# A change to a kernel

A Trainium2 kernel in raw Bass. Each change is traced through the code before it is run; then its result is given, and at the end why.

## The inputs

From the reference program:

~~~python
D_MODEL = 1024
BATCH = 1
SEQ = 256
DEPTH = 2
CTX_LEN = 256
GRID_W = 64
CHUNK = 128
BRANCH_W = 512
N_BRANCH = 3
N_HEADS_RWKV = 8
HEAD_DIM_RWKV = BRANCH_W // N_HEADS_RWKV
DECAY_LORA = 64
AAA_LORA = 64
MV_LORA = 32
GATE_LORA = 128
N_HEADS_RET = 4
HEAD_DIM_RET = BRANCH_W // N_HEADS_RET
N_HEADS_HGRN = 4
HEAD_DIM_HGRN = BRANCH_W // N_HEADS_HGRN
D_FF = 4 * D_MODEL
ROPE_BASE = 10000.0
NORM_EPS = 1e-6
RWKV_LN_EPS = 64e-5
L2_EPS = 1e-12
RWKV_SIZES = (BRANCH_W, BRANCH_W, BRANCH_W, DECAY_LORA, DECAY_LORA, AAA_LORA, AAA_LORA, GATE_LORA)
N_RWKV_IN = 3 * BRANCH_W + 2 * DECAY_LORA + 2 * AAA_LORA + GATE_LORA
N_RET_IN = 4 * BRANCH_W
N_HGRN_IN = 5 * BRANCH_W
N_GATE_IN = N_BRANCH * D_MODEL
N_IN = N_RWKV_IN + N_RET_IN + N_HGRN_IN + N_GATE_IN
kernel_name = 'hybrid_rwkv7_retnet_hgrn2_prefix_dit'
~~~

The reference program's inputs, by name, type and shape:

~~~text
x: float32 [1, 256, 1024]
c: float32 [1, 1024]
ctx: float32 [1, 256, 1024]
c_ctx: float32 [1024]
ada_w: float32 [2, 1024, 6144]
ada_b: float32 [2, 6144]
norm1_w: float32 [2, 1024]
norm2_w: float32 [2, 1024]
w_in: float32 [2, 1024, 9600]
rwkv_mu: float32 [2, 1920]
rwkv_w0: float32 [2, 2, 512]
rwkv_w_up: float32 [2, 2, 64, 512]
rwkv_a0: float32 [2, 2, 512]
rwkv_a_up: float32 [2, 2, 64, 512]
rwkv_g_up: float32 [2, 128, 512]
rwkv_k_k: float32 [2, 512]
rwkv_k_a: float32 [2, 512]
rwkv_r_k: float32 [2, 512]
rwkv_lnx_w: float32 [2, 512]
rwkv_lnx_b: float32 [2, 512]
rwkv_v0: float32 [1, 512]
rwkv_v_down: float32 [1, 1024, 32]
rwkv_v_up: float32 [1, 32, 512]
ret_decay: float32 [2, 2, 4]
hgrn_lb: float32 [2, 2, 512]
hgrn_norm_w: float32 [2, 512]
w_branch: float32 [2, 3, 512, 1024]
w_out: float32 [2, 1024, 1024]
mlp_w1: float32 [2, 1024, 4096]
mlp_w2: float32 [2, 4096, 1024]
final_norm_w: float32 [1024]
~~~

## The kernel

This version passes the check below. Parts that the changes do not touch are left out, as marked.

~~~python
import numpy as np
import concourse.bass as bass
import concourse.mybir as mybir
from contextlib import ExitStack
F32 = mybir.dt.float32
F32R = mybir.dt.float32r
U32 = mybir.dt.uint32
ALU = mybir.AluOpType
ACT = mybir.ActivationFunctionType
P = 128
D = 1024
KT = D // P
N = 512
NC = 256
L = 2
BW = 512
NT = BW // P
# ... lines 18 to 22 left out
SLOT = KT * P
RING = 6
# ... lines 25 to 30 stand in the diff
K_SCAN = 2048
K_EPS = 2560
# ... lines 33 to 43 left out
D_MOD, D_HMU, D_QMU, D_OMU, D_OMKA, D_WS1, D_WS2, D_LG, D_LOW, D_OML = (
# ... lines 45 to 47 left out
Y = [0, 2048, 4096]
# ... lines 49 to 54 left out
RW_D = [4096, 11776]
RW_SCR, RW_KK, RW_SQ, RW_KS, RW_VT = 19456, 21504, 22016, 22528, 23040
# ... lines 57 to 62 stand in the diff
WORK = 29440
COND = RW_W + 1536
# ... lines 65 to 107 left out
        self.sem, self.name, self.log, self.known, self.n = ctx.enter_context(nc.semaphore(name)), name, log, known, 0
    def step(self, key=None, by=1):
        self.n += by
        if key is not None:
            self.also(key)
        return by
# ... lines 114 to 116 left out
    def at(self, *key):
        if self.known is None:
            return 1
        name, n = self.known[key]
        assert name == self.name, (key, name, self.name)
        return n
class Banks:
    def __init__(self, psum, first, n, width, steps, known, loaded, held):
        self.psum, self.first, self.n, self.width, self.steps, self.known = psum, first, n, width, steps, known
        self.loaded, self.held, self.where, self.before = loaded, held, {}, []
        self.turn = 0
    def start_at(self, i):
        self.turn = i
# ... lines 130 to 133 left out
        self.before = sorted({self.held[i] for i in range(b, b + self.width) if i in self.held}, key=str)
# ... lines 135 to 139 left out
        drained = [self.known[("drained", *key)] for key in self.before]
        return [(self.steps[name].sem, n) for name, n in drained]
    def get(self, *key):
        b = self.first + self.where[key] * self.width
        return self.psum[:, 512 * b:512 * (b + self.width)]
def build_program(nc, known, wts, wsm, vec, con, rcon, xin, xscr, vscr, out):
    log = {}
    with ExitStack() as ctx:
# ... lines 148 to 156 left out
        vfirst = sb("v_first", [P, NT, N])
# ... lines 158 to 160 left out
        work = sb("work", [P, WORK])
        cond = work[:, COND:COND + CW * KT]
        psum = ctx.enter_context(nc.psum_tensor("psum", [P, 4096], F32))
        def same_place(of, name, shape, at=0):
# ... lines 165 to 178 left out
        big_filled, wide_filled = counter("big_filled"), counter("wide_filled")
        dense_filled = counter("dense_filled")
        vec_split, act_split = counter("vec_split"), counter("act_split")
        mid_filled, out_filled = counter("mid_filled"), counter("out_filled")
# ... lines 183 to 186 left out
        vec_rwkv, act_rwkv, pool_rwkv = counter("vec_rwkv"), counter("act_rwkv"), counter("pool_rwkv")
        vec_hgrn, act_hgrn, pool_hgrn = counter("vec_hgrn"), counter("act_hgrn"), counter("pool_hgrn")
# ... lines 189 to 198 left out
        def banks(first, n, width=1):
            return Banks(psum, first, n, width, steps, known, loaded_vectors, held)
        big, first, second = banks(0, 4), banks(0, 1), banks(1, 1)
        wide = banks(2, 1, 2)
        mid = banks(4, 2)
        outb = banks(6, 2)
# ... lines 205 to 211 left out
        split_at = {key: i for i, key in enumerate(splits)}
        def wk(off, n=N):
            return work[:, off:off + n]
        def chunks(off, n=64, at=0, step=64, m0=0):
            return work[:, off:off + M * step].rearrange("p (m t) -> p m t", t=step)[:, m0:, at:at + n]
        def kcol(off, n):
            return kc[:, off:off + n]
        def over_chunks(ap, n, m0=0):
            return ap.rearrange("p (a t) -> p a t", a=1).broadcast_to([P, M - m0, n])
        def pcol(l, name, i=0, n=1):
            o = l * NPL + COL[name] + i
            return par[:, o:o + n]
        def dcol(o, n=1):
            return der[:, o:o + n]
# ... lines 226 to 228 left out
        bones = kcol(K_BONE, P)
        eps = {"rms": kcol(K_EPS, 1), "ln": kcol(K_EPS + 1, 1), "l2": kcol(K_EPS + 2, 1)}
        segs = [(0, 0, NC), (1, NC, N)]
        def by_blocks(at, other, b, n, within=1):
# ... lines 233 to 258 left out
        def _(eng):
# ... lines 260 to 264 left out
            def split(*key):
                i, n = slot_at[key], split_at[key]
                eng.wait_ge(vec_split.sem, vec_split.at("weights split", n))
                return high[:, n % HIGHS, :], ring_r[:, i % RING, :]
# ... lines 269 to 275 left out
            def project(pool, filled, w, key, t0=0, tiles=range(KT)):
                if 0 in tiles:
                    pool.fill(*key)
                    for free in pool.freed():
                        eng.wait_ge(*free)
                ps = pool.get(*key)[:, 0:N - t0]
                for k in tiles:
                    last = rounded(ps, w, (normed_hi[:, k, t0:N], hT_r[:, k, t0:N]), k, k == 0, k == KT - 1)
                if KT - 1 in tiles:
                    last.then_inc(filled.sem, filled.step(key))
# ... lines 286 to 302 left out
            def sum_over(lhs, rhs, key, n=N):
                ps = big.fill(*key)
                for free in big.freed():
                    eng.wait_ge(*free)
                mm(ps[:, 0:n], lhs, rhs, start=True, stop=True).then_inc(big_filled.sem, big_filled.step(key))
# ... lines 308 to 355 left out
                eng.wait_ge(act_cond.sem, act_cond.at("drained", "ada rows", l_, g))
# ... lines 357 to 364 left out
            for l in range(L):
# ... lines 366 to 402 left out
                        eng.wait_ge(vec_ret.sem, vec_ret.at("drained", "rA", l, c, 2))
                        eng.wait_ge(act_ret.sem, act_ret.at("drained", "rv tile", l, 3))
# ... lines 405 to 421 left out
                def low_rank(c, d):
                    q = slice(64 * d, 64 * d + 64)
                    for j, n in enumerate(("zw", "za")):
                        ps = big.fill(n, l, c, d)
                        for free in big.freed():
                            eng.wait_ge(*free)
                        last = mm(ps, work[q, RW_W + 512 * j + P * c:RW_W + 512 * j + P * c + P],
                                  work[q, RW_SMALL + 512 * j:RW_SMALL + 512 * j + N], start=True, stop=True)
# ... lines 430 to 449 stand in the diff
                        for free in first.freed():
                            eng.wait_ge(*free)
                        last = mm(ps, wsm_up(work, wcol), work[0:32, RW_VD:RW_VD + N], start=True, stop=True)
                        last.then_inc(big_filled.sem, big_filled.step(("vgate", l, c)))
                    modulation("kk", l, c)
                    vsrc = (lambda q, m: vfirst[q, c, 64 * m:64 * m + 64]) if l == 0 else (
                        lambda q, m: work[q, RW_RKV + 1024 + 64 * m:RW_RKV + 1024 + 64 * m + 64])
# ... lines 457 to 493 left out
                        eng.wait_ge(vec_rwkv.sem, vec_rwkv.at("drained", "gk", l, c, d))
                        eng.wait_ge(act_rwkv.sem, act_rwkv.at("drained", "vT", l, c))
# ... lines 496 to 510 left out
                            eng.wait_ge(act_rwkv.sem, act_rwkv.at("drained", "Z", l, c, d, j))
# ... lines 512 to 526 left out
                    for d in range(2):
                        B = RW_D[d]
                        eng.wait_ge(vec_rwkv.sem, vec_rwkv.at("drained", "dR", l, c, d, 5))
# ... lines 530 to 532 left out
                        per_head(ps, 128, cell(B + RR), cell(B + YK, 128, 0, 128)).then_inc(wide_filled.sem, wide_filled.step(("uk", l, c, d)))
                    for d in range(2):
                        B = RW_D[d]
                        eng.wait_ge(act_rwkv.sem, act_rwkv.at("drained", "uk", l, c, d))
# ... lines 537 to 539 left out
                        per_head(ps, 64, cell(B + LT, 128, 64), cell(B + ABT), m0).then_inc(mid_filled.sem, mid_filled.step(("rr", l, c, d)))
                        ps = mid.fill("pt", l, c, d)
# ... lines 542 to 552 stand in the diff
                            if i < M - 1:
                                if i > 0:
                                    eng.wait_ge(vec_rwkv.sem, vec_rwkv.at("S", l, c, d, i))
                                if i == 1:
                                    eng.wait_ge(vec_rwkv.sem, vec_rwkv.at("drained", "pt", l, c, d))
# ... lines 558 to 572 left out
                                eng.wait_ge(vec_rwkv.sem, vec_rwkv.at("S", l, c, d, i))
# ... lines 574 to 577 left out
                                eng.wait_ge(vec_rwkv.sem, vec_rwkv.at("drained", "rr", l, c, d))
                            for h in range(2):
                                q = slice(64 * h, 64 * h + 64)
                                o = ps[q, 64 * m:64 * m + 64]
                                mm(o, work[q, RW_VT + 64 * m:RW_VT + 64 * m + 64],
                                   work[q, B + AKT + 64 * m:B + AKT + 64 * m + 64], start=True, stop=False)
                                last = mm(o, work[q, B + LT + 128 * m:B + LT + 128 * m + 64],
                                          work[q, B + ABT + 64 * m:B + ABT + 64 * m + 64], start=False, stop=(i == 0))
                                if i > 0:
                                    last = mm(o, work[q, B + YK + 64 * i:B + YK + 64 * i + 64],
                                              work[q, B + KR + 128 * m + 64:B + KR + 128 * m + 128],
# ... lines 589 to 605 stand in the diff
                    for free in mid.freed():
                        eng.wait_ge(*free)
# ... lines 608 to 642 left out
                    eng.wait_ge(act_hgrn.sem, act_hgrn.at("drained", "hl", l, h, 7))
                    eng.wait_ge(act_hgrn.sem, act_hgrn.at("drained", "hl", l, h, 8))
                    if h == 0:
                        eng.wait_ge(act_hgrn.sem, act_hgrn.at("drained", "hi tile", l, 3))
# ... lines 647 to 677 left out
                eng.wait_ge(act_hgrn.sem, act_hgrn.at("drained", "hf", l, 3, 3))
                for f in range(KT):
                    for b in range(3):
                        gate = split("ga", l, f, b)
# ... lines 682 to 733 left out
        def _(eng):
            tt, ts, stt, cp = (nc.vector.tensor_tensor, nc.vector.tensor_scalar, nc.vector.scalar_tensor_tensor,
                               nc.vector.tensor_copy)
            def drain_diag(l, h):
                eng.wait_ge(pool_hgrn.sem, pool_hgrn.at("scores clear", l, h))
                eng.wait_ge(mid_filled.sem, mid_filled.at("hd", l, h))
                msk = kc[:, K_ID:K_ID + P].bitcast(U32).rearrange("p (a t) -> p a t", a=1).broadcast_to([P, 2, P])
# ... lines 741 to 745 left out
                        vec_hgrn.sem, vec_hgrn.step(("drained", "hd", l, h) if half else None))
# ... lines 747 to 775 left out
                eng.wait_ge(act_norm.sem, act_norm.at("rms", l, which))
# ... lines 777 to 803 left out
            def weights_low(upto):
                while split_low[0] < upto:
                    n = split_low[0]
                    split_low[0] += 1
                    i = slot_at[splits[n]]
                    o = slice(0, slot_size(splits[n]))
                    eng.wait_ge(weights[i % RING].sem, 16 * (i // RING + 1))
                    eng.wait_ge(act_split.sem, act_split.at("weights high", n))
                    tt(ring_r[:, i % RING, o], ring[:, i % RING, o], high[:, n % HIGHS, o].bitcast(F32), ALU.subtract).then_inc(
                        vec_split.sem, vec_split.step(("weights split", n)))
                    eng.wait_ge(vec_split.sem, vec_split.n)
# ... lines 815 to 843 left out
            def modulation_columns(l_, g):
                eng.wait_ge(out_filled.sem, out_filled.at("ada columns", l_, g))
                ps = side.get("ada columns", l_, g)[:, 0:32].rearrange("p (j i s) -> p i j s", j=4, s=2)
                bias = pcol(l_, "adab", 16 * g, 16).rearrange("p (i j s) -> p i j s", j=4, s=1).broadcast_to([P, 4, 4, 2])
                dst = mods[l_][:, 16 * g:16 * g + 16, :].rearrange("p (i j) s -> p i j s", j=4)
                tt(dst, ps, bias, ALU.add).then_inc(vec_cond.sem, vec_cond.step(("drained", "ada columns", l_, g)))
# ... lines 850 to 862 left out
                ts(dcol(D_OMKA, 4), pcol(l, "ka", 0, 4), -1.0, 1.0, ALU.mult, ALU.add).then_inc(vec_cond.sem, vec_cond.step())
# ... lines 864 to 868 left out
            for l in range(L):
# ... lines 870 to 888 left out
                            eng.wait_ge(act_ret.sem, act_ret.at("drained", n, l, c))
# ... lines 890 to 933 left out
                                        wk(S + 128 - 128 * i, 256), ALU.mult).then_inc(vec_ret.sem, vec_ret.step(("drained", "rA", l, c, 2) if i else None))
# ... lines 935 to 947 left out
                        eng.wait_ge(act_ret.sem, act_ret.at("drained", "rg", l, c))
# ... lines 949 to 951 left out
                def mix(i, dst, key):
                    eng.wait_ge(act_rwkv.sem, act_rwkv.at("raw", l, i))
                    raw = RW_SCR
                    ctx = wants_context(l, i)
                    grid = wk(raw + 258, 396).rearrange("p (r t) -> p r t", t=66)
                    sides = wk(raw + 1166, NC)
                    tt(sides.rearrange("p (r t) -> p r t", t=GRID), grid[:, 1:5, 0:64], grid[:, 1:5, 2:66], ALU.add).then_inc(
                        vec_rwkv.sem, vec_rwkv.step())
                    eng.wait_ge(vec_rwkv.sem, vec_rwkv.n)
                    eng.wait_ge(act_rwkv.sem, act_rwkv.at("own part", l, i))
                    stt(dst[:, NC:N], sides, dcol(D_QMU + i), dst[:, NC:N], ALU.mult, ALU.add).then_inc(vec_rwkv.sem, vec_rwkv.step())
                    eng.wait_ge(vec_rwkv.sem, vec_rwkv.n)
                    eng.wait_ge(pool_rwkv.sem, pool_rwkv.at("neighbours", l, i))
                    if ctx:
                        stt(dst[:, 0:NC], wk(raw + 654, NC), dcol(D_HMU + i), dst[:, 0:NC], ALU.mult, ALU.add).then_inc(vec_rwkv.sem, vec_rwkv.step())
                        eng.wait_ge(vec_rwkv.sem, vec_rwkv.n)
                    stt(dst[:, NC:N], wk(raw + 654 + NC, NC), dcol(D_QMU + i), dst[:, NC:N], ALU.mult, ALU.add).then_inc(vec_rwkv.sem, vec_rwkv.step(key))
                    eng.wait_ge(vec_rwkv.sem, vec_rwkv.n)
                eng.wait_ge(x_saved.sem, x_saved.at("x saved", l))
                eng.wait_ge(loaded_masks.sem, loaded_masks.at("masks"))
                weights_low(split_at["small", l, 2] + 1)
                for j in range(3):
                    mix(12 + j, wk(RW_SMALL + 512 * j), ("mixed", l, 12 + j))
                    weights_low(min(split_at["small", l, j] + HIGHS, split_at["rw", l, 0, 2]) + 1)
                if l > 0:
                    weights_low(min(split_at["small", l, 3] + HIGHS, split_at["rw", l, 0, 2]) + 1)
# ... lines 978 to 996 stand in the diff
                    for d in range(2):
                        B = RW_D[d]
                        eng.wait_ge(act_rwkv.sem, act_rwkv.at("decays", l, c, d))
                        tt(wk(B + BT), wk(B + BT), wk(B + ABT), ALU.mult).then_inc(vec_rwkv.sem, vec_rwkv.step())
# ... lines 1001 to 1023 stand in the diff
                    for d in range(2):
                        B = RW_D[d]
                        kk3, W3 = chunks(RW_KK), chunks(B + WW)
# ... lines 1027 to 1030 left out
                        tt(chunks(B + KR, 64, 64, 128, m0), chunks(RW_RKV, m0=m0), chunks(B + WW)[:, m0:, :], ALU.mult).then_inc(
                            vec_rwkv.sem, vec_rwkv.step(("prepared", l, c, d)))
                        eng.wait_ge(vec_rwkv.sem, vec_rwkv.n)
                    def values():
                        mix(8 + c, vv, ("mixed", l, 8 + c))
                        if l == 0:
# ... lines 1037 to 1049 stand in the diff
                        eng.wait_ge(mid_filled.sem, mid_filled.at("tb", l, c, d))
                        tt(chunks(B + BT), chunks(B + LT), over_chunks(kcol(K_LEV, 64), 64), ALU.mult).then_inc(vec_rwkv.sem, vec_rwkv.step(("level", l, c, d, 0)))
                        eng.wait_ge(vec_rwkv.sem, vec_rwkv.n)
                        tt(chunks(B + RR), ident64(kc), chunks(B + BT), ALU.subtract).then_inc(vec_rwkv.sem, vec_rwkv.step(("R first", l, c, d)))
                        eng.wait_ge(vec_rwkv.sem, vec_rwkv.n)
                        vec_rwkv.also(("T transposed", l, c, d, 0))
                        nc.vector.transpose(wk(B + TT), wk(B + RR)).then_inc(vec_rwkv.sem, vec_rwkv.step(("T", l, c, d, 0)))
# ... lines 1057 to 1063 left out
                        tt(chunks(B + ABT, m0=m0), ps[:, m0:, 64:128], over_chunks(kcol(K_INCL + 64 * d, 64), 64, m0), ALU.mult).then_inc(vec_rwkv.sem, vec_rwkv.step(("drained", "gb", l, c, d)))
# ... lines 1065 to 1073 left out
                        tt(chunks(B + AKT, m0=m0), ps[:, m0:, 64:128], over_chunks(kcol(K_INCL + 64 * d, 64), 64, m0), ALU.mult).then_inc(vec_rwkv.sem, vec_rwkv.step(("drained", "gk", l, c, d)))
# ... lines 1075 to 1083 left out
                            tt(wk(B + o), wk(B + o), mid.get(n, l, c, d, j), ALU.subtract).then_inc(vec_rwkv.sem, vec_rwkv.step(("drained", n, l, c, d, j)))
# ... lines 1085 to 1105 left out
                                    ALU.add).then_inc(vec_rwkv.sem, vec_rwkv.step(("drained", "pt", l, c, d)))
                        eng.wait_ge(vec_rwkv.sem, vec_rwkv.n)
                    for i in range(M - 1):
                        for d in range(2):
                            B = RW_D[d]
                            m = chain_order(d)[i]
                            e = 64 * m + (63 if d == 0 else 0)
                            eng.wait_ge(mid_filled.sem, mid_filled.at("dS", l, c, d, i))
                            ts(wk(B + YK + 64 * (i + 1), 64), mid.get("dS", l, c, d, i)[:, 0:64],
# ... lines 1115 to 1145 stand in the diff
                        weights_low(split_at["hf" if h[0] < 4 else "hi", l, *(h if h[0] < 4 else h[1:])] + HIGHS)
                    if what == "P" and h[0] < 4 and h[1] == 2 and i == 1:
                        h = h[0]
                        eng.wait_ge(act_hgrn.sem, act_hgrn.at("hq silu", l, h))
                        for dd in range(2):
                            tt(wk(HG_Q_of(dd, h))[:, lo:N], wk(HG_T + 512 * (h % 2))[:, lo:N], wk(HG_F + 2048 * dd + 512 * h)[:, lo:N],
                               ALU.mult).then_inc(vec_hgrn.sem, vec_hgrn.step(("hq ready", l, h) if dd else None))
# ... lines 1153 to 1155 left out
                    elif what == "S":
# ... lines 1157 to 1166 left out
                        if j < 7:
                            diag = scores_diag(work, h)
                            for half in range(lo // NC, 2):
                                msk = kc[:, K_HLEV + 128 * j:K_HLEV + 128 * j + 128].bitcast(U32) \
# ... lines 1171 to 1200 left out
                for f in range(KT):
                    mg = wk(MG + 512 * f)[:, t0:t1]
                    weights_low(split_at["ga", l, f, 2] + HIGHS)
                    for b in range(3):
                        eng.wait_ge(dense_filled.sem, dense_filled.at("br", l, f, b))
                        eng.wait_ge(act_merge.sem, act_merge.at("drained", "ga", l, f, b))
                        sg = work[:, MG_T + 512 * ((3 * f + b) % 3):MG_T + 512 * ((3 * f + b) % 3) + n]
# ... lines 1208 to 1237 left out
                            vec_mlp.sem, vec_mlp.step(("drained", "m1", l, f)))
# ... lines 1239 to 1255 left out
        def _(eng):
# ... lines 1257 to 1263 left out
            def rsqrt(done, dst, ps, scale, e, key, drained):
                act(dst, ps, ACT.Ln, bias=eps[e], scale=scale).then_inc(done.sem, done.step(drained))
                eng.wait_ge(done.sem, done.n)
                act(dst, dst, ACT.Exp, scale=-0.5).then_inc(done.sem, done.step(key))
                eng.wait_ge(done.sem, done.n)
# ... lines 1269 to 1292 left out
                        eng.wait_ge(vec_merge.sem, vec_merge.at("drained", "ot", l, k))
# ... lines 1294 to 1296 left out
                        eng.wait_ge(vec_mlp.sem, vec_mlp.at("drained", "m2", before, k))
# ... lines 1298 to 1302 left out
            def norm(l, which):
# ... lines 1304 to 1316 left out
                for k in range(KT):
# ... lines 1318 to 1320 left out
                    for i, (sg, u0, u1) in enumerate(parts):
                        last = i == len(parts) - 1
                        if k < 2:
                            act(normed_hi[:, k, u0:u1], work[:, o + u0 - t0:o + u1 - t0], ACT.Identity,
                                bias=mods[l][:, sh + k, sg:sg + 1], scale=dcol(ws + 2 * k + sg)).then_inc(
                                    act_norm.sem, act_norm.step(("normed high", l, which, k) if last else None))
                            eng.wait_ge(act_norm.sem, act_norm.n)
                        act(hT[:, k, u0:u1], work[:, o + u0 - t0:o + u1 - t0], ACT.Identity,
                                     bias=mods[l][:, sh + k, sg:sg + 1], scale=dcol(ws + 2 * k + sg)).then_inc(act_norm.sem, act_norm.step(("h tile", l, which, k) if last else None))
# ... lines 1330 to 1341 left out
                    act_cond.sem, act_cond.step(("drained", "ada rows", l_, g)))
# ... lines 1343 to 1353 left out
            for l in range(L):
# ... lines 1355 to 1372 left out
                    act(wk(RT_V + 512 * i), dense.get("rv tile", l, i), ACT.Copy).then_inc(act_ret.sem, act_ret.step(("drained", "rv tile", l, i)))
# ... lines 1374 to 1387 left out
                                    act_ret.sem, act_ret.step(("drained", n, l, c) if to.start else None))
# ... lines 1389 to 1419 left out
                        eng.wait_ge(vec_rwkv.sem, vec_rwkv.at("mixed", l, last_mixed[0]))
# ... lines 1421 to 1444 left out
                eng.wait_ge(vec_rwkv.sem, vec_rwkv.at("mixed", l, 12))
                act(wk(RW_SMALL), wk(RW_SMALL), ACT.Tanh).then_inc(act_rwkv.sem, act_rwkv.step())
                eng.wait_ge(act_rwkv.sem, act_rwkv.n)
                eng.wait_ge(vec_rwkv.sem, vec_rwkv.at("mixed", l, 14))
                act(wk(RW_SMALL + 1024)[:, lo:N], wk(RW_SMALL + 1024)[:, lo:N], ACT.Sigmoid).then_inc(act_rwkv.sem, act_rwkv.step(("small ready", l)))
                eng.wait_ge(act_rwkv.sem, act_rwkv.n)
                for c in range(NT):
# ... lines 1452 to 1465 stand in the diff
                    def decays(c):
# ... lines 1467 to 1481 stand in the diff
                        decays(c)
                    eng.wait_ge(big_filled.sem, big_filled.at("kk norm", l, c))
                    rsqrt(act_rwkv, wk(RW_SQ), big.get("kk norm", l, c), 1.0, "l2", ("kk rms", l, c), ("drained", "kk norm", l, c))
                    eng.wait_ge(vec_rwkv.sem, vec_rwkv.at("kk ready", l, c))
                    for d in range(2):
# ... lines 1487 to 1500 stand in the diff
                            eng.wait_ge(mid_filled.sem, mid_filled.at(n, l, c, d))
                            act(dst, mid.get(n, l, c, d).rearrange("p (m t) -> p m t", t=64), ACT.Copy).then_inc(act_rwkv.sem, act_rwkv.step(("drained", n, l, c, d)))
# ... lines 1503 to 1510 left out
                                     ACT.Copy).then_inc(act_rwkv.sem, act_rwkv.step(("drained", "mv", l, c, d)))
# ... lines 1512 to 1522 left out
                    for d in range(2):
                        B = RW_D[d]
                        eng.wait_ge(wide_filled.sem, wide_filled.at("uk", l, c, d))
                        act(wk(B + LT, 1024), wide.get("uk", l, c, d), ACT.Copy, scale=-1.0).then_inc(act_rwkv.sem, act_rwkv.step(("drained", "uk", l, c, d)))
                        eng.wait_ge(act_rwkv.sem, act_rwkv.n)
                    weights_high(split_at["rw", l, c, 2] + 4)
                    if c < NT - 1:
                        tables(SIGMOID)
# ... lines 1531 to 1542 stand in the diff
                    om, low = dcol(D_OML + 8 * l + 4 * dd + h), dcol(D_LOW + 8 * l + 4 * dd + h)
                    act(F, F, ACT.Identity, bias=low, scale=om).then_inc(act_hgrn.sem, act_hgrn.step(("forget", l, h, dd)))
                    eng.wait_ge(act_hgrn.sem, act_hgrn.n)
                    act(K, K, ACT.Copy, scale=om).then_inc(act_hgrn.sem, act_hgrn.step(("keys", l, h, dd)))
                    eng.wait_ge(act_hgrn.sem, act_hgrn.n)
                eng.wait_ge(vec_rwkv.sem, vec_rwkv.at("drained", "O", l, 3, 1))
                if l == 0:
                    eng.dma_start(vscr, vfirst[:, :, :]).then_inc(v_saved.sem, v_saved.step(("v first saved",), 16))
# ... lines 1551 to 1560 left out
                                act(wk(HG_V + 512 * i), dense.get("hi tile", l, i), ACT.Copy).then_inc(act_hgrn.sem, act_hgrn.step(("drained", "hi tile", l, i)))
# ... lines 1562 to 1570 left out
                            act(K, ps, ACT.Sigmoid, scale=-1.0).then_inc(act_hgrn.sem, act_hgrn.step(("drained", "hf", l, h, dd)))
# ... lines 1572 to 1679 left out
        def _(eng):
            tt = nc.gpsimd.tensor_tensor
            eng.wait_ge(loaded_constants.sem, loaded_constants.at("constants"))
            for l in range(L):
# ... lines 1684 to 1698 left out
                def pads(c):
                    nc.gpsimd.memset(wk(RW_SCR, 654), 0.0).then_inc(pool_rwkv.sem, pool_rwkv.step(("pads rwkv", l, c)))
                    eng.wait_ge(pool_rwkv.sem, pool_rwkv.n)
                def neighbours(i):
                    eng.wait_ge(act_rwkv.sem, act_rwkv.at("raw", l, i))
                    S = RW_SCR + 654
                    if wants_context(l, i):
                        tt(wk(S, NC), wk(RW_SCR, NC), wk(RW_SCR + 2, NC), ALU.add).then_inc(pool_rwkv.sem, pool_rwkv.step())
                        eng.wait_ge(pool_rwkv.sem, pool_rwkv.n)
                    grid = wk(RW_SCR + 258, 396).rearrange("p (r t) -> p r t", t=66)
                    s3 = wk(S + NC, NC).rearrange("p (r t) -> p r t", t=GRID)
                    tt(s3, grid[:, 0:4, 1:65], grid[:, 2:6, 1:65], ALU.add).then_inc(pool_rwkv.sem, pool_rwkv.step(("neighbours", l, i)))
                    eng.wait_ge(pool_rwkv.sem, pool_rwkv.n)
                eng.wait_ge(vec_ret.sem, vec_ret.at("ret y", l, 3))
                eng.wait_ge(loaded_masks.sem, loaded_masks.at("masks"))
# ... lines 1714 to 1724 stand in the diff
                        B = RW_D[d]
                        tt(wk(B + BT), wk(B + BT), wk(RW_KK), ALU.mult).then_inc(pool_rwkv.sem, pool_rwkv.step(("b ready", l, c, d)))
                        eng.wait_ge(pool_rwkv.sem, pool_rwkv.n)
                    neighbours(8 + c)
                    for j in range(1, 6):
                        for d in range(2):
# ... lines 1731 to 1734 left out
                            elif j == 2:
                                eng.wait_ge(vec_rwkv.sem, vec_rwkv.at("R first", l, c, d))
                            else:
                                eng.wait_ge(mid_filled.sem, mid_filled.at("Z", l, c, d, j - 2))
# ... lines 1739 to 1750 stand in the diff
                    eng.wait_ge(pool_hgrn.sem, pool_hgrn.n)
                for what, h, i in hgrn_order():
# ... lines 1753 to 1864 left out
def lay_out(inp):
# ... lines 1866 to 1869 left out
    rw = np.cumsum([0, BW, BW, BW, 128, 128, 128])
# ... lines 1871 to 1951 left out
~~~

## The check

Each version is built for the chip and then run in the instruction-level simulator with its race detector on. The run must end, and the outputs must be finite and agree with the reference within bounds. A version can fail by a data race, a semaphore race, a deadlock, NaN or inf, wrong values, a read of memory that it has not written, or a refusal by the build. The simulator fills memory that was never written with NaN and refuses most reads of bytes that still belong to an earlier tile.

## Change 1, to the kernel above

~~~diff
--- before.py
+++ after.py
@@ -25,6 +25,7 @@
 HIGHS = 4
 AHEAD = 3
 DECAY = float(np.exp(-0.5))
+KEY_TILES = {1: (0, 1), 2: (2, 3), 3: (4, 5), 4: (6, 7)}
 K_ID, K_ONE, K_BONE, K_CENTRE = 0, 128, 256, 384
 K_STRICT, K_INCL, K_LEV = 512, 640, 768
 K_HLEV = 1152
@@ -57,6 +58,9 @@
 RW_RKV, RW_SMALL, RW_W, RW_VD = 23552, 25088, 26624, 28928
 (KR, BT, KTI, LT, TT, ABT, MT, AKT, RR, YK, BTT, KTT, WW) = (
     0, 1024, 1536, 2048, 2560, 3072, 3584, 4096, 4608, 5120, 6144, 6656, 7168)
+OUT_Y, OUT_SQ, OUT_RMS, OUT_BONUS = [
+    3 * [RW_D[0] + of] + [RW_SCR + 512 * i] for i, of in enumerate((AKT, BTT, KTT, MT))]
+V_GATE, V_STEP = RW_D[1] + RR, RW_D[1] + TT
 HG_F, HG_Q, HG_K, HG_A, HG_V, HG_T = 6144, 10240, 14336, 18432, 24576, 26624
 GATE_HI, MG_HI, MG, Y_HI, MG_T = 6144, 10240, 14336, 18432, 24576
 HID_HI, HID_LO, NORMED_HI, HID_T = 0, 10240, 14336, 18432
@@ -430,20 +434,16 @@
                         last.then_inc(big_filled.sem, big_filled.step((n, l, c, d)))
                 for c in range(NT):
                     wcol = slice(P * c, P * c + P)
-                    project(big, big_filled, split("rw", l, c, 1), ("rkv", l, c, 1))
-                    project(big, big_filled, split("rw", l, c, 0), ("rkv", l, c, 0), lo)
                     if c == 0:
+                        project(big, big_filled, split("rw", l, c, 1), ("rkv", l, c, 1))
+                        project(big, big_filled, split("rw", l, c, 0), ("rkv", l, c, 0), lo)
                         eng.wait_ge(act_rwkv.sem, act_rwkv.at("small ready", l))
                         for d in range(2):
                             low_rank(c, d)
-                    ahead_of_sum = 0 if c == 0 else 2 if l == 0 else 5
-                    values_slot = split("rw", l, c, 2)
-                    if ahead_of_sum:
-                        project(second, big_filled, values_slot, ("rkv", l, c, 2), 0, range(ahead_of_sum))
                     eng.wait_ge(pool_rwkv.sem, pool_rwkv.at("kk squared", l, c))
-                    big.start_at(2)
+                    big.start_at(2 if c == 0 else 0)
                     sum_over(bones, wk(RW_SQ), ("kk norm", l, c))
-                    project(second, big_filled, values_slot, ("rkv", l, c, 2), 0, range(ahead_of_sum, KT))
+                    project(second, big_filled, split("rw", l, c, 2), ("rkv", l, c, 2))
                     if l > 0:
                         eng.wait_ge(act_rwkv.sem, act_rwkv.at("drained", "small", l, 3))
                         ps = first.fill("vgate", l, c)
@@ -542,11 +542,18 @@
                         for free in mid.freed():
                             eng.wait_ge(*free)
                         per_head(ps, 64, cell(B + LT, 128, 64), cell(B + BTT)).then_inc(mid_filled.sem, mid_filled.step(("pt", l, c, d)))
+                    if c < NT - 1:
+                        big.start_at(1)
+                        low_rank(c + 1, 0)
+                        low_rank(c + 1, 1)
+                        next_keys = split("rw", l, c + 1, 1)
                     for d in range(2):
                         outb.fill("O", l, c, d)
                         for free in outb.freed():
                             eng.wait_ge(*free)
                     for i in range(M):
+                        if c < NT - 1 and i in KEY_TILES:
+                            project(big, big_filled, next_keys, ("rkv", l, c + 1, 1), 0, KEY_TILES[i])
                         for d in range(2):
                             B = RW_D[d]
                             m = chain_order(d)[i]
@@ -589,17 +596,17 @@
                                               start=False, stop=True)
                             if i == M - 1:
                                 last.then_inc(out_filled.sem, out_filled.step(("O", l, c, d)))
-                    big.start_at(0)
                     if c < NT - 1:
-                        low_rank(c + 1, 0)
-                    if c < NT - 1:
-                        low_rank(c + 1, 1)
+                        big.start_at(0)
+                        project(big, big_filled, split("rw", l, c + 1, 0), ("rkv", l, c + 1, 0), lo)
+                    big.start_at(2)
                     eng.wait_ge(vec_rwkv.sem, vec_rwkv.at("bonus terms", l, c))
                     sum_over(bones, wk(RW_KS)[:, lo:N], ("bonus", l, c), w)
-                    eng.wait_ge(pool_rwkv.sem, pool_rwkv.at("centred squared", l, c))
-                    sum_over(bones, wk(RW_SCR + 512)[:, lo:N], ("var", l, c), w)
                     sum_over(work[:, RW_W + 1024 + P * c:RW_W + 1024 + P * c + P], wk(RW_SMALL + 1024)[:, lo:N],
                              ("gate", l, c), w)
+                    eng.wait_ge(pool_rwkv.sem, pool_rwkv.at("centred squared", l, c))
+                    big.start_at(1)
+                    sum_over(bones, wk(OUT_SQ[c])[:, lo:N], ("var", l, c), w)
                 def hdiag(h):
                     eng.wait_ge(vec_hgrn.sem, vec_hgrn.at("hq ready", l, h))
                     ps = mid.fill("hd", l, h)
@@ -978,19 +985,18 @@
                 else:
                     modulation_columns(0, 1)
                 ks = wk(RW_KS)[:, lo:N]
-                def low_rank_parts(c):
-                    for d in range(2):
-                        eng.wait_ge(act_rwkv.sem, act_rwkv.at("decay sigmoid", l, c, d))
-                        G, sg, msk = wk(RW_D[d] + LT), wk(RW_D[d] + WW), kcol(K_SCAN, N)
-                        if d == 1:
-                            G, sg = G[:, ::-1], sg[:, ::-1]
-                        nc.vector.tensor_tensor_scan(G, msk, sg, 0.0, ALU.mult, ALU.add).then_inc(vec_rwkv.sem, vec_rwkv.step(("decay sums", l, c, d)))
-                        eng.wait_ge(vec_rwkv.sem, vec_rwkv.n)
-                    for d in range(2):
-                        B = RW_D[d]
-                        eng.wait_ge(act_rwkv.sem, act_rwkv.at("a sigmoid", l, c, d))
-                        ts(wk(B + KTI), wk(B + BT), pcol(l, "ka", c), dcol(D_OMKA + c), ALU.mult, ALU.add).then_inc(vec_rwkv.sem, vec_rwkv.step())
-                        eng.wait_ge(vec_rwkv.sem, vec_rwkv.n)
+                def decay_sums(c, d):
+                    eng.wait_ge(act_rwkv.sem, act_rwkv.at("decay sigmoid", l, c, d))
+                    G, sg, msk = wk(RW_D[d] + RR), wk(RW_D[d] + KTI), kcol(K_SCAN, N)
+                    if d == 1:
+                        G, sg = G[:, ::-1], sg[:, ::-1]
+                    nc.vector.tensor_tensor_scan(G, msk, sg, 0.0, ALU.mult, ALU.add).then_inc(vec_rwkv.sem, vec_rwkv.step(("decay sums", l, c, d)))
+                    eng.wait_ge(vec_rwkv.sem, vec_rwkv.n)
+                def replacement_rates(c, d):
+                    B = RW_D[d]
+                    eng.wait_ge(act_rwkv.sem, act_rwkv.at("a sigmoid", l, c, d))
+                    ts(wk(B + KTI), wk(B + BT), pcol(l, "ka", c), dcol(D_OMKA + c), ALU.mult, ALU.add).then_inc(vec_rwkv.sem, vec_rwkv.step())
+                    eng.wait_ge(vec_rwkv.sem, vec_rwkv.n)
                 def decayed(c):
                     tt(ks, wk(RW_D[0] + KTI)[:, lo:N], wk(RW_D[1] + KTI)[:, lo:N], ALU.add).then_inc(vec_rwkv.sem, vec_rwkv.step())
                     eng.wait_ge(vec_rwkv.sem, vec_rwkv.n)
@@ -1001,23 +1007,26 @@
                         eng.wait_ge(vec_rwkv.sem, vec_rwkv.n)
                         tt(wk(B + KTI), wk(B + KTI), wk(B + ABT), ALU.mult).then_inc(vec_rwkv.sem, vec_rwkv.step())
                         eng.wait_ge(vec_rwkv.sem, vec_rwkv.n)
-                for c in range(NT):
-                    r, k = wk(RW_RKV), wk(RW_RKV + 512)
-                    vv = vfirst[:, c, :] if l == 0 else wk(RW_RKV + 1024)
+                r, k = wk(RW_RKV), wk(RW_RKV + 512)
+                def keys_mixed(c):
                     mix(4 + c, k, ("mixed", l, 4 + c))
                     ts(wk(RW_KK), k, pcol(l, "kk", c), None, ALU.mult).then_inc(vec_rwkv.sem, vec_rwkv.step(("kk raw", l, c)))
                     eng.wait_ge(vec_rwkv.sem, vec_rwkv.n)
+                for c in range(NT):
+                    vv = vfirst[:, c, :] if l == 0 else wk(RW_RKV + 1024)
                     if c == 0:
+                        keys_mixed(c)
                         mix(c, r, ("mixed", l, c))
-                        low_rank_parts(0)
+                        for d in range(2):
+                            decay_sums(0, d)
+                        for d in range(2):
+                            replacement_rates(0, d)
                         decayed(0)
                     for d in range(2):
                         B = RW_D[d]
                         tt(wk(B + KTI), wk(B + KTI), k, ALU.mult).then_inc(vec_rwkv.sem, vec_rwkv.step())
                         eng.wait_ge(vec_rwkv.sem, vec_rwkv.n)
                     weights_low(split_at["rw", l, c, 2] + 1)
-                    if c > 0:
-                        mix(c, r, ("mixed", l, c))
                     eng.wait_ge(act_rwkv.sem, act_rwkv.at("kk rms", l, c))
                     tt(wk(RW_KK), wk(RW_KK), wk(RW_SQ), ALU.mult).then_inc(vec_rwkv.sem, vec_rwkv.step(("kk ready", l, c)))
                     eng.wait_ge(vec_rwkv.sem, vec_rwkv.n)
@@ -1037,13 +1046,13 @@
                             vec_rwkv.also(("v ready", l, c))
                             return
                         eng.wait_ge(v_back.sem, v_back.at("v first back"))
-                        tt(wk(RW_SCR + 512), vfirst[:, c, :], vv, ALU.subtract).then_inc(vec_rwkv.sem, vec_rwkv.step())
+                        tt(wk(V_STEP), vfirst[:, c, :], vv, ALU.subtract).then_inc(vec_rwkv.sem, vec_rwkv.step())
                         eng.wait_ge(vec_rwkv.sem, vec_rwkv.n)
                     def values_gated():
                         eng.wait_ge(act_rwkv.sem, act_rwkv.at("vgate sigmoid", l, c))
-                        tt(wk(RW_SCR + 512), wk(RW_SCR + 512), wk(RW_SCR), ALU.mult).then_inc(vec_rwkv.sem, vec_rwkv.step())
+                        tt(wk(V_STEP), wk(V_STEP), wk(V_GATE), ALU.mult).then_inc(vec_rwkv.sem, vec_rwkv.step())
                         eng.wait_ge(vec_rwkv.sem, vec_rwkv.n)
-                        tt(vv, vv, wk(RW_SCR + 512), ALU.add).then_inc(vec_rwkv.sem, vec_rwkv.step(("v ready", l, c)))
+                        tt(vv, vv, wk(V_STEP), ALU.add).then_inc(vec_rwkv.sem, vec_rwkv.step(("v ready", l, c)))
                         eng.wait_ge(vec_rwkv.sem, vec_rwkv.n)
                     def first_level(d):
                         B = RW_D[d]
@@ -1115,31 +1124,40 @@
                                         work[:, B + WW + e:B + WW + e + 1], None, ALU.mult).then_inc(vec_rwkv.sem, vec_rwkv.step(("S", l, c, d, i + 1)))
                             eng.wait_ge(vec_rwkv.sem, vec_rwkv.n)
                             vec_rwkv.also(("drained", "dS", l, c, d, i))
+                        if c < NT - 1:
+                            if i == 1:
+                                weights_low(split_at["rw", l, c, 2] + 4)
+                            if i in (2, 3):
+                                decay_sums(c + 1, i - 2)
+                            if i == 4:
+                                replacement_rates(c + 1, 0)
+                                replacement_rates(c + 1, 1)
+                    if c < NT - 1:
+                        keys_mixed(c + 1)
                     eng.wait_ge(out_filled.sem, out_filled.at("O", l, c, 0))
-                    cp(wk(RW_SCR)[:, lo:N], outb.get("O", l, c, 0)[:, lo:N]).then_inc(vec_rwkv.sem, vec_rwkv.step(("drained", "O", l, c, 0)))
+                    cp(wk(OUT_Y[c])[:, lo:N], outb.get("O", l, c, 0)[:, lo:N]).then_inc(vec_rwkv.sem, vec_rwkv.step(("drained", "O", l, c, 0)))
                     eng.wait_ge(vec_rwkv.sem, vec_rwkv.n)
                     eng.wait_ge(out_filled.sem, out_filled.at("O", l, c, 1))
-                    tt(wk(RW_SCR)[:, lo:N], wk(RW_SCR)[:, lo:N], outb.get("O", l, c, 1)[:, lo:N], ALU.add).then_inc(vec_rwkv.sem, vec_rwkv.step(("drained", "O", l, c, 1)))
+                    tt(wk(OUT_Y[c])[:, lo:N], wk(OUT_Y[c])[:, lo:N], outb.get("O", l, c, 1)[:, lo:N], ALU.add).then_inc(vec_rwkv.sem, vec_rwkv.step(("drained", "O", l, c, 1)))
                     eng.wait_ge(vec_rwkv.sem, vec_rwkv.n)
                     vec_rwkv.also(("centred", l, c))
+                    eng.wait_ge(big_filled.sem, big_filled.at("bonus", l, c))
+                    tt(wk(OUT_BONUS[c])[:, lo:N], big.get("bonus", l, c)[:, 0:w], vv[:, lo:N], ALU.mult).then_inc(vec_rwkv.sem, vec_rwkv.step(("drained", "bonus", l, c)))
+                    eng.wait_ge(vec_rwkv.sem, vec_rwkv.n)
                     if c < NT - 1:
-                        low_rank_parts(c + 1)
-                    eng.wait_ge(big_filled.sem, big_filled.at("bonus", l, c))
-                    tt(wk(RW_SCR + 1536)[:, lo:N], big.get("bonus", l, c)[:, 0:w], vv[:, lo:N], ALU.mult).then_inc(vec_rwkv.sem, vec_rwkv.step(("drained", "bonus", l, c)))
+                        mix(c + 1, r, ("mixed", l, c + 1))
+                        decayed(c + 1)
+                    eng.wait_ge(act_rwkv.sem, act_rwkv.at("rwkv rms", l, c))
+                    tt(wk(OUT_Y[c])[:, lo:N], wk(OUT_Y[c])[:, lo:N], wk(OUT_RMS[c])[:, lo:N], ALU.mult).then_inc(vec_rwkv.sem, vec_rwkv.step())
                     eng.wait_ge(vec_rwkv.sem, vec_rwkv.n)
-                    eng.wait_ge(act_rwkv.sem, act_rwkv.at("rwkv rms", l, c))
-                    tt(wk(RW_SCR)[:, lo:N], wk(RW_SCR)[:, lo:N], wk(RW_SCR + 1024)[:, lo:N], ALU.mult).then_inc(vec_rwkv.sem, vec_rwkv.step())
+                    ts(wk(OUT_Y[c])[:, lo:N], wk(OUT_Y[c])[:, lo:N], pcol(l, "lnw", c), pcol(l, "lnb", c), ALU.mult, ALU.add).then_inc(vec_rwkv.sem, vec_rwkv.step())
                     eng.wait_ge(vec_rwkv.sem, vec_rwkv.n)
-                    ts(wk(RW_SCR)[:, lo:N], wk(RW_SCR)[:, lo:N], pcol(l, "lnw", c), pcol(l, "lnb", c), ALU.mult, ALU.add).then_inc(vec_rwkv.sem, vec_rwkv.step())
-                    eng.wait_ge(vec_rwkv.sem, vec_rwkv.n)
-                    tt(wk(RW_SCR)[:, lo:N], wk(RW_SCR)[:, lo:N], wk(RW_SCR + 1536)[:, lo:N], ALU.add).then_inc(vec_rwkv.sem, vec_rwkv.step())
+                    tt(wk(OUT_Y[c])[:, lo:N], wk(OUT_Y[c])[:, lo:N], wk(OUT_BONUS[c])[:, lo:N], ALU.add).then_inc(vec_rwkv.sem, vec_rwkv.step())
                     eng.wait_ge(vec_rwkv.sem, vec_rwkv.n)
                     eng.wait_ge(big_filled.sem, big_filled.at("gate", l, c))
-                    tt(wk(Y[0] + 512 * c)[:, lo:N], wk(RW_SCR)[:, lo:N], big.get("gate", l, c)[:, 0:w], ALU.mult).then_inc(vec_rwkv.sem, vec_rwkv.step(("drained", "gate", l, c)))
+                    tt(wk(Y[0] + 512 * c)[:, lo:N], wk(OUT_Y[c])[:, lo:N], big.get("gate", l, c)[:, 0:w], ALU.mult).then_inc(vec_rwkv.sem, vec_rwkv.step(("drained", "gate", l, c)))
                     eng.wait_ge(vec_rwkv.sem, vec_rwkv.n)
-                    if c < NT - 1:
-                        decayed(c + 1)
-                    else:
+                    if c == NT - 1:
                         weights_low(split_at["rw", l, c, 2] + 4)
                 for what, h, i in hgrn_order():
                     if what == "P" and i == 1:
@@ -1452,14 +1470,14 @@
                     def low_rank(c, d):
                         B = RW_D[d]
                         eng.wait_ge(big_filled.sem, big_filled.at("zw", l, c, d))
-                        act(wk(B + WW), big.get("zw", l, c, d), ACT.Sigmoid, bias=pcol(l, "w0", 4 * d + c)).then_inc(act_rwkv.sem, act_rwkv.step(("drained", "zw", l, c, d)))
+                        act(wk(B + KTI), big.get("zw", l, c, d), ACT.Sigmoid, bias=pcol(l, "w0", 4 * d + c)).then_inc(act_rwkv.sem, act_rwkv.step(("drained", "zw", l, c, d)))
                         eng.wait_ge(act_rwkv.sem, act_rwkv.n)
                         act_rwkv.also(("decay sigmoid", l, c, d))
                         eng.wait_ge(big_filled.sem, big_filled.at("za", l, c, d))
                         act(wk(B + BT), big.get("za", l, c, d), ACT.Sigmoid, bias=pcol(l, "a0", 4 * d + c)).then_inc(act_rwkv.sem, act_rwkv.step(("drained", "za", l, c, d)))
                         eng.wait_ge(act_rwkv.sem, act_rwkv.n)
                         act_rwkv.also(("a sigmoid", l, c, d))
-                    def project(j):
+                    def project(c, j):
                         eng.wait_ge(big_filled.sem, big_filled.at("rkv", l, c, j))
                         dst = vfirst[:, c, :] if j == 2 and l == 0 else wk(RW_RKV + 512 * j)
                         raw(4 * j + c, dst, (second if j == 2 else big).get("rkv", l, c, j), ("drained", "rkv", l, c, j))
@@ -1467,15 +1485,13 @@
                         for d in range(2):
                             B = RW_D[d]
                             eng.wait_ge(vec_rwkv.sem, vec_rwkv.at("decay sums", l, c, d))
-                            act(wk(B + WW), wk(B + LT), ACT.Exp, scale=-DECAY).then_inc(act_rwkv.sem, act_rwkv.step())
+                            act(wk(B + WW), wk(B + RR), ACT.Exp, scale=-DECAY).then_inc(act_rwkv.sem, act_rwkv.step())
                             eng.wait_ge(act_rwkv.sem, act_rwkv.n)
-                            act(wk(B + ABT), wk(B + LT), ACT.Exp, scale=DECAY).then_inc(act_rwkv.sem, act_rwkv.step(("decays", l, c, d)))
+                            act(wk(B + ABT), wk(B + RR), ACT.Exp, scale=DECAY).then_inc(act_rwkv.sem, act_rwkv.step(("decays", l, c, d)))
                             eng.wait_ge(act_rwkv.sem, act_rwkv.n)
-                    if c > 0:
-                        eng.wait_ge(pool_rwkv.sem, pool_rwkv.at("pads rwkv", l, c - 1))
-                    project(1)
-                    project(0)
                     if c == 0:
+                        project(c, 1)
+                        project(c, 0)
                         low_rank(c, 0)
                         low_rank(c, 1)
                         tables(LOG_EXP)
@@ -1487,14 +1503,13 @@
                         e = 0 if d == 0 else 63
                         act(chunks(RW_D[d] + KR, 1, e, 128), chunks(RW_KK, 1, e), ACT.Copy).then_inc(act_rwkv.sem, act_rwkv.step(("edges", l, c, d)))
                         eng.wait_ge(act_rwkv.sem, act_rwkv.n)
-                    project(2)
+                    project(c, 2)
                     for d in range(2):
                         B = RW_D[d]
                         for n, dst in (("tkk", chunks(B + YK, 64, 64, 128)), ("tb", chunks(B + BTT)), ("tk", chunks(B + KTT))):
                             if l > 0 and d == 1 and n == "tkk":
-                                eng.wait_ge(vec_rwkv.sem, vec_rwkv.at("mixed", l, 8 + c))
                                 eng.wait_ge(big_filled.sem, big_filled.at("vgate", l, c))
-                                act(wk(RW_SCR), first.get("vgate", l, c), ACT.Sigmoid, bias=pcol(l, "v0", c)).then_inc(act_rwkv.sem, act_rwkv.step(("drained", "vgate", l, c)))
+                                act(wk(V_GATE), first.get("vgate", l, c), ACT.Sigmoid, bias=pcol(l, "v0", c)).then_inc(act_rwkv.sem, act_rwkv.step(("drained", "vgate", l, c)))
                                 tables(LOG_EXP)
                                 eng.wait_ge(act_rwkv.sem, act_rwkv.n)
                                 act_rwkv.also(("vgate sigmoid", l, c))
@@ -1531,12 +1546,15 @@
                         low_rank(c + 1, 0)
                         low_rank(c + 1, 1)
                         tables(LOG_EXP)
+                        eng.wait_ge(vec_rwkv.sem, vec_rwkv.at("bonus terms", l, c))
+                        project(c + 1, 1)
+                        eng.wait_ge(out_filled.sem, out_filled.at("O", l, c, 1))
+                        decays(c + 1)
+                        project(c + 1, 0)
                     eng.wait_ge(big_filled.sem, big_filled.at("var", l, c))
-                    rsqrt(act_rwkv, wk(RW_SCR + 1024)[:, lo:N], big.get("var", l, c)[:, 0:w], 1.0 / 64, "ln", ("rwkv rms", l, c),
+                    rsqrt(act_rwkv, wk(OUT_RMS[c])[:, lo:N], big.get("var", l, c)[:, 0:w], 1.0 / 64, "ln", ("rwkv rms", l, c),
                           ("drained", "var", l, c))
-                    if c < NT - 1:
-                        decays(c + 1)
-                    else:
+                    if c == NT - 1:
                         tables(SIGMOID)
                 def gate_affine(h, dd):
                     F, K = wk(HG_F + 2048 * dd + 512 * h), wk(HG_K + 2048 * dd + 512 * h)
@@ -1714,11 +1732,14 @@
                 pads(-1)
                 for j in range(3):
                     neighbours(12 + j)
-                for c in range(NT):
+                def keys_squared(c):
                     neighbours(4 + c)
                     eng.wait_ge(vec_rwkv.sem, vec_rwkv.at("kk raw", l, c))
                     tt(wk(RW_SQ), wk(RW_KK), wk(RW_KK), ALU.mult).then_inc(pool_rwkv.sem, pool_rwkv.step(("kk squared", l, c)))
                     eng.wait_ge(pool_rwkv.sem, pool_rwkv.n)
+                for c in range(NT):
+                    if c == 0:
+                        keys_squared(0)
                     neighbours(c)
                     eng.wait_ge(vec_rwkv.sem, vec_rwkv.at("kk ready", l, c))
                     for d in range(2):
@@ -1739,12 +1760,11 @@
                             tt(chunks(B + (KTI if j % 2 else BT)), chunks(B + LT),
                                         over_chunks(kcol(K_LEV + 64 * j, 64), 64), ALU.mult).then_inc(pool_rwkv.sem, pool_rwkv.step(("level", l, c, d, j)))
                             eng.wait_ge(pool_rwkv.sem, pool_rwkv.n)
+                    if c < NT - 1:
+                        keys_squared(c + 1)
                     eng.wait_ge(vec_rwkv.sem, vec_rwkv.at("centred", l, c))
-                    tt(wk(RW_SCR + 512)[:, lo:N], wk(RW_SCR)[:, lo:N], wk(RW_SCR)[:, lo:N], ALU.mult).then_inc(pool_rwkv.sem, pool_rwkv.step(("centred squared", l, c)))
+                    tt(wk(OUT_SQ[c])[:, lo:N], wk(OUT_Y[c])[:, lo:N], wk(OUT_Y[c])[:, lo:N], ALU.mult).then_inc(pool_rwkv.sem, pool_rwkv.step(("centred squared", l, c)))
                     eng.wait_ge(pool_rwkv.sem, pool_rwkv.n)
-                    if c < NT - 1:
-                        eng.wait_ge(vec_rwkv.sem, vec_rwkv.at("drained", "gate", l, c))
-                        pads(c)
                 eng.wait_ge(vec_rwkv.sem, vec_rwkv.at("drained", "gate", l, 3))
                 for h in range(4):
                     nc.gpsimd.memset(wk(HG_A + 1536 * h, 1536), 0.0).then_inc(pool_hgrn.sem, pool_hgrn.step(("scores clear", l, h)))
~~~

### Trace

1. The hunks in order:
 - Constants: `KEY_TILES`, the lists `OUT_Y/SQ/RMS/BONUS`, and `V_GATE`, `V_STEP`.
 - TensorE start of c: the rkv 1 and rkv 0 projections only for c==0, the split value projection made whole, kk norm placed by `start_at(2 if c == 0 else 0)`.
 - TensorE chain: `low_rank(c+1)` before it, key tiles inside it, rkv 0 after it, then bonus, gate, var in banks 2, 3, 1.
 - VectorE: the scan goes KTI -> RR; `keys_mixed`, `decay_sums`, `replacement_rates` move into or just after chain c; outputs use the OUT buffers; the value step uses d1 TT and RR.
 - ScalarE: zw goes to KTI, Exp reads RR, `project(c, j)` moves ahead, the vgate wait on "mixed" 8+c goes.
 - GpSimd: `keys_squared(c+1)` before centred squared, `pads(c)` removed.

2. Addresses. d0 starts at 4096 and d1 at 11776; d1 ends at 11776+7680 = 19456 = RW_SCR. For c=0..2, OUT_Y = 8192, OUT_SQ = 10240, OUT_RMS = 10752, OUT_BONUS = 7680, each 512 wide and disjoint. For c=3 they are 19456, 19968, 20480, 20992, ending at 21504 = RW_KK. V_GATE = 16384 and V_STEP = 14336. Nothing overlaps within a set.

3. Banks for c<3. `big.start_at(1)`: zw0 in 1, za0 in 2, zw1 in 3, za1 in 0. Banks 2 and 3 also hold the wide uk, whose drain TensorE has already waited for. The key group then takes bank 1 at i=1, and its `freed` waits for zw0's drain. ScalarE runs `low_rank(c+1)` after draining uk, needing nothing from the chain. rkv 0 takes bank 0 (after za1), bonus 2 (after za0), gate 3 (after zw1), var 1 (after rkv 1 drained). Next c: kk norm in 0 after rkv 0, `second` in 1 after var, vgate in 0 after kk norm. Every predecessor is drained by work ahead of the dependent wait.

4. Does splitting the key group break accumulation? Tiles run (0,1), (2,3), (4,5), (6,7) at i=1..4. The start flag goes on k=0 only and `fill` runs only with tile 0. Between them the visible chain writes outb (6,7) and mid (4,5). The Trainium skill's PSUM page confines a first matmul's clearing to its own bank, so bank 1 keeps its partial sum. The increment comes at k=7, i=4.

5. Weights. Let s = index of rw c 2. `next_keys = split(...)` makes TensorE wait for s+1 before chain trip 0, yet the new `weights_low(s+4)` runs on VectorE only after trip 1. Is that a cycle? In the old code `mix(4+c+1)` also needed split s+1 and came before that iteration's `weights_low`; the old text from the chain loop to its end splits nothing for c<3. So the passing code must split s+1 in left-out VectorE lines ahead of the chain, which depend on TensorE no further than pt. The new split wait comes after the pt fill, so no cycle shows. s+2 is first needed after the chain and s+3 in the next c, and the i==1 call covers both. On the high side s+3 reuses slot (s-1)%4, that of rw c 0, already consumed.

6. Early writes into KTI and BT. They hold levels 1..5 (`KTI if j % 2 else BT`). ScalarE writes them after uk of both d, and TensorE issued uk after VectorE's `dR ... 5`, which needs the last level product. Those readers are closed. RR is read by uk, and the scan at i=2 waits for "decay sigmoid", which follows the uk drain. Where the pt drain stores its result, and what dS reads, is left out; a use of RR, KTI or BT there would be a fault. The visible chain operands are VT, AKT, LT, ABT, YK, KR and WW, none of them early targets.

7. Scan order: i=2 scans d0 KTI -> RR, i=3 scans d1, and i=4 overwrites both KTI from BT. All are on VectorE with waits between, so the sigmoid is consumed before its overwrite. With M=8 the loop reaches i=6, so all run.

8. `decays(c+1)` overwrites WW and ABT. ScalarE waits for `out_filled.at("O", l, c, 1)`. That matmul waited for S(d1, 7), and VectorE forms S(d0, 7) before it, so all WW reads are over; the ABT reads by TensorE precede in order. `decayed(c+1)` waits for "decays", and overwrites KS only after VectorE saw "bonus" filled.

9. Keys ahead. ScalarE waits for "bonus terms" before overwriting k; that step is not among the chain or tail lines, so it precedes them on VectorE. Raw also waits for the last mix, 8+c. GpSimd has finished `neighbours(8 + c)` and the levels before `keys_squared(c+1)`. VectorE `keys_mixed` waits for raw and neighbours, both independent of centred. Then O, centred, bonus, `mix(c+1)`: GpSimd supplies kk squared, centred squared, then `neighbours(c+1)`. ScalarE supplies project 1, decays, project 0, then var. This order closes, also at c=2. RW_KK's readers of c (kk squared, kk ready, b ready, edges, and the use of `kk3` just before prepared) are earlier.

10. Removed pads. RW_SCR was clobbered by the vgate, the value step and the outputs. The first two are now in d1, and the outputs for c<3 in d0. Neighbour sums begin at +654 and sides at +1166, beyond the 654 padded elements. Zeros from `pads(-1)` survive until c=3 writes SCR, after `mixed 11`; the next layer calls `pads(-1)` again.

11. OUT buffers against c+1. OUT_Y[c] is written after O(c,0), when d0's AKT is no longer read. MT, BTT and KTT are written after bonus, centred and var, all beyond the chain. ScalarE's tb and tk drains of c+1 come after its wait on "kk ready", which VectorE reaches after its last use of OUT_RMS and OUT_Y; the `var` matmul has read OUT_SQ by then. The early decays write only WW and ABT, neither an OUT buffer.

12. V_GATE and V_STEP for l=1. ScalarE writes V_GATE after its own Exp reads of RR, with a completed wait. VectorE writes V_STEP in `values()`, after the last TT use of c-1. The danger is `first_level(1)` writing RR and TT between `values()` and the end of `values_gated()`. The call order is left out. vgate stands before d1's tkk drain, which fits values being finished first, though no printed line proves it.

13. Weighing: no visible cycle, stale bank or uninitialised read was found. The riskiest new access visible is the scan into RR during the chain, closed against uk by the "decay sigmoid" wait. Remaining doubt is the unseen pt destination and the order of `values_gated()` against `first_level(1)`; a fault in either would give a race or wrong values. The forecast is a pass.

Verdict before the run: it passes the check (chance of passing: 79 in 100).

### Result

The version passed the check.

## Why change 1 passed

A near version failed with a data race:

~~~text
RaceCondition: Single-core race (core 0)
WRITE(work) without proper synchronization with prior op READ(work) which is DVE instruction #519, but this WRITE is only synchronized with DVE instructions through #514.
Prior Instruction I-18377 : DVE TensorTensor wait:S[big_filled]>=46 out=[dt.float32@work_set+1536:[[29440, 128], [1, 512]]] in=[dt.float32@work_set+8192:[[29440, 128], [1, 512]], dt.float32@psum_set+1536:[[4096, 128], [1, 512]]] op=AluOpType.mult  update:S[vec_rwkv]++1
[cut]
~~~

From that version to this one (the hunks that bear on the fault; 3 others are left out):

~~~diff
--- before.py
+++ after.py
@@ -59,5 +59,6 @@
 (KR, BT, KTI, LT, TT, ABT, MT, AKT, RR, YK, BTT, KTT, WW) = (
     0, 1024, 1536, 2048, 2560, 3072, 3584, 4096, 4608, 5120, 6144, 6656, 7168)
-OUT_Y, OUT_SQ, OUT_RMS, OUT_BONUS = RW_D[0] + AKT, RW_D[0] + BTT, RW_D[0] + KTT, RW_D[0] + MT
+OUT_Y, OUT_SQ, OUT_RMS, OUT_BONUS = [
+    3 * [RW_D[0] + of] + [RW_SCR + 512 * i] for i, of in enumerate((AKT, BTT, KTT, MT))]
 V_GATE, V_STEP = RW_D[1] + RR, RW_D[1] + TT
 HG_F, HG_Q, HG_K, HG_A, HG_V, HG_T = 6144, 10240, 14336, 18432, 24576, 26624
@@ -1135,12 +1136,12 @@
                         keys_mixed(c + 1)
                     eng.wait_ge(out_filled.sem, out_filled.at("O", l, c, 0))
-                    cp(wk(OUT_Y)[:, lo:N], outb.get("O", l, c, 0)[:, lo:N]).then_inc(vec_rwkv.sem, vec_rwkv.step(("drained", "O", l, c, 0)))
+                    cp(wk(OUT_Y[c])[:, lo:N], outb.get("O", l, c, 0)[:, lo:N]).then_inc(vec_rwkv.sem, vec_rwkv.step(("drained", "O", l, c, 0)))
                     eng.wait_ge(vec_rwkv.sem, vec_rwkv.n)
                     eng.wait_ge(out_filled.sem, out_filled.at("O", l, c, 1))
-                    tt(wk(OUT_Y)[:, lo:N], wk(OUT_Y)[:, lo:N], outb.get("O", l, c, 1)[:, lo:N], ALU.add).then_inc(vec_rwkv.sem, vec_rwkv.step(("drained", "O", l, c, 1)))
+                    tt(wk(OUT_Y[c])[:, lo:N], wk(OUT_Y[c])[:, lo:N], outb.get("O", l, c, 1)[:, lo:N], ALU.add).then_inc(vec_rwkv.sem, vec_rwkv.step(("drained", "O", l, c, 1)))
                     eng.wait_ge(vec_rwkv.sem, vec_rwkv.n)
                     vec_rwkv.also(("centred", l, c))
                     eng.wait_ge(big_filled.sem, big_filled.at("bonus", l, c))
-                    tt(wk(OUT_BONUS)[:, lo:N], big.get("bonus", l, c)[:, 0:w], vv[:, lo:N], ALU.mult).then_inc(vec_rwkv.sem, vec_rwkv.step(("drained", "bonus", l, c)))
+                    tt(wk(OUT_BONUS[c])[:, lo:N], big.get("bonus", l, c)[:, 0:w], vv[:, lo:N], ALU.mult).then_inc(vec_rwkv.sem, vec_rwkv.step(("drained", "bonus", l, c)))
                     eng.wait_ge(vec_rwkv.sem, vec_rwkv.n)
                     if c < NT - 1:
@@ -1148,12 +1149,12 @@
                         decayed(c + 1)
                     eng.wait_ge(act_rwkv.sem, act_rwkv.at("rwkv rms", l, c))
-                    tt(wk(OUT_Y)[:, lo:N], wk(OUT_Y)[:, lo:N], wk(OUT_RMS)[:, lo:N], ALU.mult).then_inc(vec_rwkv.sem, vec_rwkv.step())
+                    tt(wk(OUT_Y[c])[:, lo:N], wk(OUT_Y[c])[:, lo:N], wk(OUT_RMS[c])[:, lo:N], ALU.mult).then_inc(vec_rwkv.sem, vec_rwkv.step())
                     eng.wait_ge(vec_rwkv.sem, vec_rwkv.n)
-                    ts(wk(OUT_Y)[:, lo:N], wk(OUT_Y)[:, lo:N], pcol(l, "lnw", c), pcol(l, "lnb", c), ALU.mult, ALU.add).then_inc(vec_rwkv.sem, vec_rwkv.step())
+                    ts(wk(OUT_Y[c])[:, lo:N], wk(OUT_Y[c])[:, lo:N], pcol(l, "lnw", c), pcol(l, "lnb", c), ALU.mult, ALU.add).then_inc(vec_rwkv.sem, vec_rwkv.step())
                     eng.wait_ge(vec_rwkv.sem, vec_rwkv.n)
-                    tt(wk(OUT_Y)[:, lo:N], wk(OUT_Y)[:, lo:N], wk(OUT_BONUS)[:, lo:N], ALU.add).then_inc(vec_rwkv.sem, vec_rwkv.step())
+                    tt(wk(OUT_Y[c])[:, lo:N], wk(OUT_Y[c])[:, lo:N], wk(OUT_BONUS[c])[:, lo:N], ALU.add).then_inc(vec_rwkv.sem, vec_rwkv.step())
                     eng.wait_ge(vec_rwkv.sem, vec_rwkv.n)
                     eng.wait_ge(big_filled.sem, big_filled.at("gate", l, c))
-                    tt(wk(Y[0] + 512 * c)[:, lo:N], wk(OUT_Y)[:, lo:N], big.get("gate", l, c)[:, 0:w], ALU.mult).then_inc(vec_rwkv.sem, vec_rwkv.step(("drained", "gate", l, c)))
+                    tt(wk(Y[0] + 512 * c)[:, lo:N], wk(OUT_Y[c])[:, lo:N], big.get("gate", l, c)[:, 0:w], ALU.mult).then_inc(vec_rwkv.sem, vec_rwkv.step(("drained", "gate", l, c)))
                     eng.wait_ge(vec_rwkv.sem, vec_rwkv.n)
                     if c == NT - 1:
~~~

The fragile place is the last output block, c=3, beside the HGRN stage that reuses `work`. ScalarE enters that stage after `vec_rwkv.at("drained", "O", l, 3, 1)`, not after the gate. `HG_F` spans 6144 to 10240.

In the near version `OUT_Y` was `RW_D[0] + AKT` = 8192 for every c. The message's prior read is the gate multiply for c=3: it writes `Y[0] + 512 * 3` = 1536, reads 8192, and reads PSUM at 1536, bank 3. From the add that drains O for d=1, the VectorE operations are bonus, rms multiply, `ts`, bonus add and gate. If the gate is #519, that add is #514, the last one the write was ordered behind. The write is likely ScalarE's `HG_F` for h=0, dd=1, at 6144+2048 = 8192; the message cuts its name.

This version's lists put c=3 at `RW_SCR + 512 * i`, 19456 to 21504. That range lies in `HG_A`, 18432 to 24576, which GpSimd clears only after `vec_rwkv.at("drained", "gate", l, 3)`, the last VectorE read. For c<3 the d0 buffers are safe from this stage, because its entry wait names c=3. The rule, that a reuse must be ordered behind the last reader, comes from the message and the code's waits.

On a chip. No chip run of this version is shown, and a pass in the simulator leaves that open.

The trace in hindsight. The forecast was right. Steps 3 to 11 close banks, chain order and pads, but the trace never tests the c=3 buffers against the HGRN buffers. Step 2 computes "For c=3 they are 19456, 19968, 20480, 20992" and checks overlap only "within a set"; why c=3 differs, and the GpSimd wait on the c=3 gate, are missing. Steps 5, 6 and 12 rested on left-out lines: the split of s+1, the pt destination, and `values_gated()` against `first_level(1)`. The pass settles those three for the simulator.

To carry over. When output scratch moves inside a shared work buffer, overlay the last iteration's addresses on the next stage's buffers, and check that each first writer there is ordered behind the last reader, not only behind an earlier drain.
